# A change to a kernel

A Trainium2 kernel in Tile. Each change is traced through the code before it is run; then its result is given, and at the end why.

## The inputs

From the reference program:

~~~python
D_MODEL = 1024
BATCH = 1
SEQ = 1024
DEPTH = 1
N_Q_HEADS = 8
HEAD_DIM = 64
N_KV_GROUPS = 2
ATTN_WIDTH = N_Q_HEADS * HEAD_DIM
CMP_BLOCK = 32
CMP_STRIDE = 16
CMP_HIDDEN = 256
SEL_BLOCK = 64
SEL_TOPN = 16
WINDOW = 512
Q_BLOCK = 128
LRU_WIDTH = D_MODEL - ATTN_WIDTH
LRU_BLOCKS = 8
LRU_BLOCK_DIM = LRU_WIDTH // LRU_BLOCKS
CONV_WIDTH = 4
LRU_C = 8.0
IN_WIDTH = ATTN_WIDTH + 6 * N_KV_GROUPS * HEAD_DIM + 3 * N_Q_HEADS + 2 * LRU_WIDTH
D_FF = 2816
NORM_EPS = 1e-6
kernel_name = 'hymba_nsa_rglru_macaron_sandwich'
_drawn_inputs = setup_inputs
def setup_inputs(seed: int = 0) -> dict:
    key = jax.random.key(seed)
    keys = iter(jax.random.split(key, 40))
    def nrm(shape, scale):
        return jax.random.normal(next(keys), shape, jnp.float32) * scale
    def gain(n):
        return 1.0 + nrm((DEPTH, n), 0.02)
    D, L = D_MODEL, DEPTH
    u = jax.random.uniform(next(keys), (L, LRU_WIDTH), jnp.float32, minval=0.9, maxval=0.999)
    sig = u ** (1.0 / LRU_C)
    lru_lambda = jnp.log(sig) - jnp.log1p(-sig)
    return {
        'x': nrm((BATCH, SEQ, D), 1.0),
        'ffn1_pre_g': gain(D), 'ffn1_post_g': gain(D),
        'ffn1_w_gate': nrm((L, D, D_FF), D ** -0.5), 'ffn1_w_up': nrm((L, D, D_FF), D ** -0.5),
        'ffn1_w_down': nrm((L, D_FF, D), D_FF ** -0.5),
        'mix_pre_g': gain(D), 'mix_post_g': gain(D),
        'w_in': nrm((L, D, IN_WIDTH), D ** -0.5),
        'cmp_k_pe': nrm((L, CMP_BLOCK, HEAD_DIM), 0.1),
        'cmp_k_w1': nrm((L, CMP_BLOCK * HEAD_DIM, CMP_HIDDEN), (CMP_BLOCK * HEAD_DIM) ** -0.5),
        'cmp_k_w2': nrm((L, CMP_HIDDEN, HEAD_DIM), CMP_HIDDEN ** -0.5),
        'cmp_v_pe': nrm((L, CMP_BLOCK, HEAD_DIM), 0.1),
        'cmp_v_w1': nrm((L, CMP_BLOCK * HEAD_DIM, CMP_HIDDEN), (CMP_BLOCK * HEAD_DIM) ** -0.5),
        'cmp_v_w2': nrm((L, CMP_HIDDEN, HEAD_DIM), CMP_HIDDEN ** -0.5),
        'conv_w': nrm((L, CONV_WIDTH, LRU_WIDTH), CONV_WIDTH ** -0.5),
        'conv_b': nrm((L, LRU_WIDTH), 0.01),
        'lru_w_a': nrm((L, LRU_BLOCKS, LRU_BLOCK_DIM, LRU_BLOCK_DIM), LRU_BLOCK_DIM ** -0.5),
        'lru_b_a': nrm((L, LRU_WIDTH), 0.01),
        'lru_w_x': nrm((L, LRU_BLOCKS, LRU_BLOCK_DIM, LRU_BLOCK_DIM), LRU_BLOCK_DIM ** -0.5),
        'lru_b_x': nrm((L, LRU_WIDTH), 0.01),
        'lru_lambda': lru_lambda,
        'attn_out_g': gain(ATTN_WIDTH), 'lru_out_g': gain(LRU_WIDTH),
        'w_out': nrm((L, D, D), D ** -0.5),
        'ffn2_pre_g': gain(D), 'ffn2_post_g': gain(D),
        'ffn2_w_gate': nrm((L, D, D_FF), D ** -0.5), 'ffn2_w_up': nrm((L, D, D_FF), D ** -0.5),
        'ffn2_w_down': nrm((L, D_FF, D), D_FF ** -0.5),
    }
def setup_inputs(seed=0):
    import zlib
    import numpy as np
    out = dict(_drawn_inputs(seed))
    spreads = {}
    factors = {'ffn1_pre_g': 3.48,
     'ffn1_post_g': 5.428,
     'mix_pre_g': 3.009,
     'mix_post_g': 13.101,
     'cmp_k_pe': 8.0,
     'lru_b_a': 54.135,
     'lru_b_x': 41.422,
     'attn_out_g': 23.895,
     'lru_out_g': 25.622,
     'ffn2_pre_g': 19.656,
     'ffn2_post_g': 36.445,
     'cmp_v_pe': 5.31,
     'conv_b': 4.517}
    for name, (base, spread) in spreads.items():
        noise = np.random.default_rng([zlib.crc32(name.encode()), seed]).standard_normal(out[name].shape)
        drawn = base * np.exp(spread * noise) if base else spread * noise
        out[name] = __import__('jax').numpy.asarray(drawn.astype(out[name].dtype))
    for name, factor in factors.items():
        out[name] = (out[name] * factor).astype(out[name].dtype)
    return out
~~~

## The kernel

This version passes the check below. Parts that the changes do not touch are left out, as marked.

~~~python
from contextlib import ExitStack
import concourse.bass as bass
import concourse.tile as tile
from concourse import mybir
from concourse._compat import with_exitstack
from concourse.masks import make_identity
F32 = mybir.dt.float32
F32R = mybir.dt.float32r
BF16 = mybir.dt.bfloat16
AF = mybir.ActivationFunctionType
OP = mybir.AluOpType
PSUM = bass.MemoryType.PSUM
DRAM = bass.MemoryType.DRAM
D = 1024
T = 1024
HT = 512
DFF = 2816
NH = 8
DH = 64
NC = 63
LRU = 512
EPS = 1e-6
NEG = -1.0e32
CAP = 1.0e28
NP = 11
WR, WH, WS = 4, 6, 6
EARLY = {"1": 5, "2": 11}
SC, AV, PJ, PT_ = 3, 1, 2, 2
SB, PTB = 5, 3
SKEW, LAG = 2, 2
XRES = 2, 3
QUOTA = 8, 15
IDLE = 10
SLOW = 8, 6
BESIDE = dict(rows=5, more=2, res=12, hats=2)
XS, CA, HX = 3, 3, 6
LATE = 5
ESUM = 2
GELU_C = 0.7978845608028654
COL = dict(q=0, kc=512, vc=640, ks=768, vs=896, kw=1024, vw=1152, gl=1280, xr=1304, xg=1816)
@with_exitstack
def layer(ctx: ExitStack, tc: tile.TileContext, I: dict, out: bass.AP):
    nc = tc.nc
    def pool(stack, name, **kw):
        kw.setdefault("reuse_waits", "tile")
        return stack.enter_context(tc.tile_pool(name=name, bufs=1, **kw))
    const = pool(ctx, "const")
    small = pool(ctx, "small")
    wp = pool(ctx, "wp")
    dram = pool(ctx, "dram", space=DRAM, reuse_waits="pool")
    tt = nc.vector.tensor_tensor
    idt = const.tile([128, 128], F32, name="idt")
    make_identity(nc, idt)
    mhalf = const.tile([128, 1], F32, name="mhalf")
    nc.vector.memset(mhalf, -0.5)
    ones = const.tile([128, 1], F32, name="ones")
    nc.vector.memset(ones, 1.0)
    banks = {}
    def psum(stack, name, *groups):
        banks.clear()
        for i, tags in enumerate(groups):
            pl = pool(stack, f"{name}{i}", space=PSUM)
            banks.update({tag: (pl, n) for tag, n in tags.items()})
    def ptile(tag):
        pl, n = banks[tag]
        return pl.tile([128, 512], F32, name=tag, bufs=n)
    turns = {}
    def either(tags=("pa", "pb")):
        turns[tags] = turns.get(tags, -1) + 1
        return ptile(tags[turns[tags] % len(tags)])
    plan = [("ffn1_pre_g", 8), ("mix_pre_g", 8), ("ffn2_pre_g", 8), ("attn_out_g", 4), ("lru_out_g", 4),
            ("conv_b", 4), ("lru_b_a", 4), ("lru_b_x", 4), ("lru_lambda", 4), ("conv_w", 16)]
    PCOL = {}
    par = const.tile([128, 64], F32, name="par")
    def load_params(at, names):
        rows = const.tile([64, 128], F32, name="rows")
        n0 = n1 = at
        for name, n in names:
            src = I[name][0]
            src = src.rearrange("w (k p) -> (w k) p", p=128) if name == "conv_w" else src.rearrange("(k p) -> k p", p=128)
            nc.sync.dma_start(rows[n1 - n0:n1 - n0 + n, :], src)
            PCOL[name] = n1
            n1 += n
        pp = ptile("pa")
        nc.tensor.transpose(pp[:, :n1 - n0], rows[:n1 - n0], idt[:n1 - n0, :n1 - n0])
        nc.vector.tensor_copy(par[:, n0:n1], pp[:, :n1 - n0])
    def pcol(name, k):
        return par[:, PCOL[name] + k:PCOL[name] + k + 1]
    def bcast_row(dst, vec, scale):
        nc.gpsimd.dma_start(dst, bass.AP(tensor=vec.tensor, offset=vec.offset, ap=[[0, 128], [1, D]]))
        if scale != 1.0:
            nc.vector.tensor_scalar(dst, dst, scale, None, op0=OP.mult)
    def stat(name, shape=(128, 1), bufs=8):
        return small.tile(list(shape), F32, name=name, bufs=bufs)
    def rsqrt_mean(ss, n):
        v = stat("v")
        nc.vector.tensor_scalar(v, ss, 1.0 / n, EPS, op0=OP.mult, op1=OP.add)
        r = stat("r")
        nc.gpsimd.tensor_tensor(r, v, mhalf, op=OP.pow)
        return r
    def rms_scale(src, pl):
        junk = pl.tile([128, D], BF16, name="junk", tag="xs", bufs=2)
        ss = stat("ss")
        nc.scalar.activation(junk, src, AF.Square, accum_out=ss)
        return rsqrt_mean(ss, D)
    def split(hi, lo, src, sc=None):
        if sc is None:
            nc.scalar.activation(hi, src, AF.Copy)
            tt(lo, src, hi.bitcast(F32), op=OP.subtract)
        else:
            nc.scalar.activation(hi, src, AF.Copy, scale=sc)
            nc.vector.scalar_tensor_tensor(lo, src, sc, hi.bitcast(F32), op0=OP.mult, op1=OP.subtract)
    def halves(src, n=512, pool_lo=False):
        w = wp.tile([128, 2, 512], F32R, name="wh", bufs=WH)
        hi, lo = w[:, 0, :n], w[:, 1, :n]
        if pool_lo:
            nc.scalar.activation(hi, src, AF.Copy)
            nc.gpsimd.tensor_tensor(lo, src, hi.bitcast(F32), op=OP.subtract)
        else:
            split(hi, lo, src)
        return w
    def raw():
        return wp.tile([128, 2, 512], F32, name="wr", bufs=WR)
    def mm3(p, a, b, start, stop, fresh=True):
        nc.tensor.matmul(p, a[0], b[0], start=start and fresh, stop=False, skip_group_check=not fresh)
        nc.tensor.matmul(p, a[0], b[1], start=False, stop=False, skip_group_check=not fresh)
        nc.tensor.matmul(p, a[1], b[0], start=False, stop=stop, skip_group_check=not fresh)
    def cols(w, k, n=128):
        return w[:, 0, k * n:(k + 1) * n], w[:, 1, k * n:(k + 1) * n]
    def transposed(rows, dt, tag):
        p = ptile(tag) if isinstance(tag, str) else either(tag)
        for t in range(4):
            nc.tensor.transpose(p[:, t * 128:(t + 1) * 128], rows[t][:, dt * 128:(dt + 1) * 128], idt)
        return p
    def then(*gens):
        for g in gens:
            yield from g
    def residual(pl, h, f, g, src, dst, norm, ahead=1):
        x, r = {}, {}
        for n in range(6):
            if n < 4:
                t = n
                x[t] = pl.tile([128, D], F32, name="xres", bufs=ahead)
# ... lines 144 to 155 left out
            yield
    def slow(gen, n):
        for _ in gen:
            for _ in range(n):
                yield
    def run(gen):
        while True:
            try:
                next(gen)
            except StopIteration as e:
                return e.value
    def merge(*gens):
        live = [[g, n, 0, *most] for g, n, *most in gens]
        while live:
            it = min(live, key=lambda v: (v[2] + 0.5) / v[1])
            it[2] += 1
            if it[3:] and it[2] > it[1] or next(it[0], live) is live:
                live.remove(it)
    def rows_of(pl, name):
        return [pl.tile([128, D], F32, name=f"{name}{t}") for t in range(4)]
    hid = dram.tile([7, NP, 128, HT], F32, name="hid")
    hid0 = dram.tile([max(EARLY.values()), 128, HT], F32, name="hid0")
    spill = dram.tile([max(EARLY.values()), 2, 128, HT], F32, name="spill")
    spill_a = dram.tile([4, 128, 2, HT], F32, name="spill_a")
    turn = [0]
    class Ffn:
        def __init__(self, name, gname, wg, wu, wd, gpost, src, dst, norm):
            self.name, self.g = name, gname
            self.Wgu = [I[w][0].rearrange("(k p) f -> p k f", p=128) for w in (wg, wu)]
            self.Wd = I[wd][0].rearrange("(k p) d -> p k d", p=128)
            self.gpost, self.src, self.dst, self.norm = I[gpost][0], src, dst, norm
            self.ahead = None
            self.XH, self.A, self.pair, self.tags = {}, {}, {}, ("pa", "pb")
            self.ttags = self.tags
            self.early_tiles = EARLY[name]
            self.sxa, self.sap, self.sx, self.sxf = (ExitStack() for _ in range(4))
            self.xa = pool(self.sxa, "xa" + name, side="right")
        def open_outputs(self):
            self.ws, self.ap = (pool(self.sap, n + self.name, side="right") for n in ("ws", "ap"))
        def open_rows(self):
            self.xc = pool(self.sx, "xc" + self.name)
            return [self.xc.tile([128, D], F32, name="xrow", tag=f"xh5_{t}") for t in range(4)]
        def open_parts(self):
            self.xb, self.xd = (pool(self.sx, n + self.name) for n in ("xb", "xd"))
            self.xf = pool(self.sxf, "xf" + self.name)
        def sum(self, tp, a, b, op, eng):
            s = tp.tile([128, HT], F32, name="xs", bufs=XS)
            eng.tensor_tensor(s, a, b, op=op)
            return s
        def hat(self, pl, i, k, a):
            x = self.XH[i, k] = pl.tile([128, 2, HT], F32R, name=f"xh{i}_{k}", tag=f"xh{i}_{k}")
            split(x[:, 0], x[:, 1], a)
        def part_tile(self, dt, h):
            if dt < 4:
                return self.xf.tile([128, HT], F32, name=f"x{h}_{dt}")
            if h == 0:
                self.pair[dt] = self.xd.tile([128, 2, HT], F32, name="xp", tag=f"xh7_{dt - 4}")
            return self.pair[dt][:, h]
        def part(self, rows, dt, x, eng=None):
            p = transposed(rows, dt, self.ttags)
            if eng is None:
                nc.scalar.activation(x, p, AF.Copy, scale=pcol(self.g, dt))
            else:
                eng.tensor_scalar(x, p, pcol(self.g, dt), None, op0=OP.mult)
            return x
        def build0(self, rows, tp=None):
            for k in range(4):
                pair = tp.tile([128, 2, HT], F32, name="xt", tag="xres", bufs=XRES[0]) if tp else None
                for dt in (k, k + 4):
                    x = pair[:, dt // 4] if tp else self.part_tile(dt, 0)
                    self.A[dt] = self.part(rows, dt, x, None if dt < 4 else nc.vector)
                if tp:
                    nc.sync.dma_start(spill_a[k], pair)
                self.hat(self.xa, 1, k, self.A[k])
                yield
                self.hat(self.xa, 2, k, self.A[k + 4])
                yield
        def reload(self):
            for k in range(4):
                for dt in (k, k + 4):
                    self.A[dt] = self.part_tile(dt, 0)
                    nc.sync.dma_start(self.A[dt], spill_a[k, :, dt // 4])
        def build1(self, rows):
            A, B = self.A, {}
# ... lines 240 to 259 left out
        def wsum(self, a, b, op, every):
            s = self.ws.tile([128, 512], F32, name="ws", bufs=WS)
            turn[0] += 1
            (nc.vector if turn[0] % every == 0 else nc.gpsimd).tensor_tensor(s, a, b, op=op)
            return s
        def load(self, m, f, js=(0, 1)):
            r = {}
            for j in js:
                r[j] = raw()
                nc.sync.dma_start(r[j].rearrange("p a (k n) -> p (a k) n", k=4),
                                  self.Wgu[m][:, :, (f + j * NP) * 128:(f + j * NP + 1) * 128])
            return r
        def prod_steps(self, i, w, q, start=True):
            w = halves(w)
            for k in range(4):
                mm3(q, cols(w, k), (self.XH[i, k][:, 0], self.XH[i, k][:, 1]), k == 0, k == 3, start)
                yield
        def prod(self, *args):
            run(self.prod_steps(*args))
        def keep(self, name, bufs=2):
            return (self.ap if name == "ca" else self.at).tile([128, HT], F32, name=name, bufs=bufs)
        def place(self, h, j):
            return (self.ap if (h, j) == (0, 0) else self.at).tile([128, HT], F32, name=f"S{h}{j}", bufs=2)
        def out(self, S, m, to, h, j, c):
            if m == 0:
                if (h, j) not in S:
                    S[h, j] = self.place(h, j)
                nc.scalar.activation(S[h, j], c, AF.Silu)
            else:
                tt(S[h, j], S[h, j], c, op=OP.mult)
                if to is not None:
                    nc.sync.dma_start(to, S[h, j])
        def early(self):
            for f in range(self.early_tiles):
                S, q, r = {}, [], {}
                for m in range(2):
                    r[m] = self.ahead if self.ahead and m == 0 else self.load(m, f, (0,))
                    if m == 0:
                        self.ahead = None
                    q.append(either(self.tags))
                    yield from self.prod_steps(1, r[m][0][:, 0], q[m])
                    a = self.keep("ca", CA)
                    nc.scalar.activation(a, q[m], AF.Copy)
                    nc.sync.dma_start(spill[f, m], a)
                for m in range(2):
                    yield from self.prod_steps(2, r[m][0][:, 1], q[m], False)
                    self.out(S, m, hid0[f], 0, 0, q[m])
                    yield
        def unit(self, f, m, S, last):
# ... lines 309 to 340 left out
            self.out(S, m, hid[3, f], 0, 1, x)
            self.prod(7, self.wsum(b22, b12, OP.subtract, ESUM), c, False)
            if m == 0:
                y = S[1, 1] = self.place(1, 1)
            else:
                y = self.keep("cy", 1)
            tt(y, c, p1, op=OP.add)
            self.out(S, m, hid[1, f], 1, 1, y)
            if last:
                tt(e, c, e, op=OP.add)
                c = either(self.tags)
            t4 = self.wsum(b21, t2, OP.subtract, ESUM)
            yield
            self.prod(4, t4, c, last)
            tt(e, c, e, op=OP.add)
            self.out(S, m, hid[0, f], 1, 0, e)
            if m == 0:
                return
            s1, s2, s4 = (self.at.tile([128, HT], F32, name=n) for n in ("s1", "s2", "s4"))
# ... lines 360 to 365 left out
            tt(s4, S[1, 1], s2, op=OP.subtract)
            nc.sync.dma_start(hid[2, f], s4)
        def hidden(self):
            self.at = pool(self.sap, "at" + self.name)
            last = iter(())
            for f in range(NP):
                S = {}
                for m in range(2):
                    u = self.unit(f, m, S, (f, m) == (NP - 1, 1))
                    next(u)
                    run(last)
                    next(u)
                    last = u
            run(last)
        def down(self, under=None, beside=None, last=False):
            for s in (self.sap, self.sx, self.sxa):
                s.close()
            sp, s1, s0, sh, sl = (ExitStack() for _ in range(5))
            if under:
                under()
            rp = pool(sp, "rp" + self.name, side="right")
            f1 = {1: rows_of(pool(s1, "f1" + self.name, side="right"), "f1_")}
            f1[0] = rows_of(pool(s0, "f0" + self.name, side="right"), "f0_")
            self.ws = self.hp = pool(sh, "hp" + self.name)
            self.wl = pool(sl, "wl" + self.name)
            g = rp.tile([128, D], F32, name="gpost")
            bcast_row(g, self.gpost, 0.5)
            def res(h):
                return residual(rp, h, f1[h], g, self.src, self.dst, self.norm)
            self.products(f1, lambda: res(0), beside(f1[0]) if beside else (), Last(self, rp, g) if last else None)
            sl.close()
            sh.close()
            return f1, res(1), sp, s1, s0
        def products(self, f1, done, beside, last):
            Wd = self.Wd
            T2 = [self.wl.tile([128, 512], F32, name=f"t2_{f}") for f in range(NP)]
            def block(r, n, k, j, f):
                nc.sync.dma_start(r[:, n], Wd[:, f + k * NP, j * 512:(j + 1) * 512])
                return r[:, n]
            def blocks(f, *need):
                W = {}
# ... lines 407 to 417 left out
            def xhat(i, f):
                x = self.hp.tile([128, HT], F32, name="hx", bufs=HX)
                nc.sync.dma_start(x, hid[i - 1, f])
                return x
            def mul(acc, x, w, f, start=True):
                for t in range(4):
                    mm3(acc[t], cols(x, t), (w[:, 0], w[:, 1]), f == 0, f == NP - 1, start)
            def L(h, t):
                return f1[h][t][:, 0:512]
            def R(h, t):
                return f1[h][t][:, 512:1024]
            def next_w(b, f):
                return halves(blocks(f, b)[b])
# ... lines 431 to 436 left out
            for f in range(NP):
                W = blocks(f, (0, 0), (0, 1), (1, 1))
# ... lines 439 to 448 left out
            for f in range(NP):
                x = halves(xhat(7, f))
                W = blocks(f, (0, 1), (1, 1))
# ... lines 452 to 454 left out
            for f in range(NP):
                x = halves(xhat(4, f))
                W = blocks(f, (1, 0))
# ... lines 458 to 480 left out
    class Last:
        def __init__(self, ffn, rp, g):
            self.ffn, self.rp, self.g, self.x, self.w = ffn, rp, g, {}, {}
        def ready(self, f, x, w):
            for to, s, n in ((self.x, x, "xl"), (self.w, w, "wl")):
                to[f] = self.ffn.wl.tile([128, 2, 512], F32R, name=f"{n}{f}")
                split(to[f][:, 0], to[f][:, 1], s)
        def rows(self, x, m, acc, late):
            src, dst, g = self.ffn.src, self.ffn.dst, self.g
            head = []
            for t in range(4):
                rs = slice(HT + t * 128, HT + (t + 1) * 128)
                nc.sync.dma_start(x[t], src[rs])
                junk = self.rp.tile([128, D], BF16, name="junk", tag="xs", bufs=2)
                ss = stat("ss")
                nc.scalar.activation(junk[:, 512:], m[t][:, 512:], AF.Square, accum_out=ss)
                v = stat("vl")
                nc.vector.tensor_scalar(v, ss, 1.0 / D, EPS, op0=OP.mult, op1=OP.add)
                nc.gpsimd.tensor_tensor(m[t][:, 512:], m[t][:, 512:], g[:, 512:], op=OP.mult)
                head.append(v)
            for t in range(4):
                p = acc[t]
                for f in late:
                    mm3(p, cols(self.x[f], t), (self.w[f][:, 0], self.w[f][:, 1]), False, f == NP - 1)
                L = m[t][:, :512]
                tt(L, p, L, op=OP.add)
                junk = self.rp.tile([128, D], BF16, name="junk", tag="xs", bufs=2)
                ss, v, r = stat("ss"), stat("v"), stat("r")
                nc.scalar.activation(junk[:, :512], L, AF.Square, accum_out=ss)
                tt(L, L, g[:, :512], op=OP.mult)
# ... lines 511 to 516 left out
    X = I["x"][0]
    h1 = dram.tile([T, D], F32, name="h1")
    h2 = dram.tile([T, D], F32, name="h2")
    dq = [[dram.tile([128, 2, HT], F32, name=f"dq{h}{c}") for c in range(4)] for h in range(2)]
    dy = [[dram.tile([8, 128, 256], F32, name=f"dy{h}{pr}") for pr in range(2)] for h in range(2)]
    dl = [dram.tile([512, HT], F32, name=f"dl{h}") for h in range(2)]
    K2 = {which: dram.tile([128, T], F32, name="d" + which) for which in ("kc", "vc")}
    fps, sr1, sr0 = (ExitStack() for _ in range(3))
    psum(fps, "psf", dict(pa=4), dict(pb=4))
    F1 = Ffn("1", "ffn1_pre_g", "ffn1_w_gate", "ffn1_w_up", "ffn1_w_down", "ffn1_post_g", X, h1, True)
    def load_rows(rows, h):
        for t in range(4):
            nc.sync.dma_start(rows[t], X[h * HT + t * 128:h * HT + (t + 1) * 128])
    def norm_rows(rows):
        for t in range(4):
            r = rms_scale(rows[t], rp)
            nc.vector.tensor_scalar(rows[t], rows[t], r, None, op0=OP.mult)
    load_params(0, plan[:1])
    rows1 = F1.open_rows()
# ... lines 536 to 538 left out
    rows0 = [F1.xb.tile([128, D], F32, name="xrow0", tag=f"xh3_{t}") for t in range(4)]
# ... lines 540 to 542 left out
    norm_rows(rows0)
    run(F1.build0(rows0))
    early = F1.early()
    for _ in range(18):
        next(early)
    norm_rows(rows1)
    sr1.close()
# ... lines 550 to 552 left out
    def to_T(pl, rows, res, tag):
        for dt in range(8):
            p = transposed(rows, dt, tag)
            x = pl.tile([128, 2, HT], F32R, name=f"xT{dt}")
            split(x[:, 0], x[:, 1], p, pcol("mix_pre_g", dt))
            res.append(x)
            yield
# ... lines 560 to 568 left out
    KA = kv.tile([128, 2, 2, T], F32R, name="KA")
    V = kv.tile([128, 8, 2, 2, 128], F32R, name="V")
    KC = kv.tile([128, 2, 64], F32R, name="KC")
    VC = kv.tile([64, 2, 128], F32R, name="VC")
    gates = kv.tile([128, 8, 24], F32, name="gates")
    DS = kv.tile([128, 1024], F32, name="DS")
    DW = kv.tile([128, 640], F32, name="DW")
    DC = kv.tile([128, 128], F32, name="DC")
    qsc = kv.tile([128, 4], F32, name="qsc")
    def tables():
        nc.vector.memset(KC.bitcast(F32)[:, :, 63:64], 0.0)
        nc.vector.memset(VC.bitcast(F32), 0.0)
        for h in range(NH):
            nc.vector.memset(qsc[(h % 2) * 64:(h % 2) * 64 + 64, h // 2:h // 2 + 1], 2.0 ** (h - 2))
        for tl, n, step, base in ((DS, 1024, 1, -896), (DW, 640, 1, -512), (DC, 128, 16, -865)):
            nc.gpsimd.iota(tl, pattern=[[step, n]], base=base, channel_multiplier=-1,
                           allow_small_or_imprecise_dtypes=True)
            nc.gpsimd.affine_select(tl, tl, pattern=[[-step, n]], compare_op=OP.is_ge, fill=NEG, base=-base,
                                    channel_multiplier=1)
        nc.gpsimd.affine_select(DW, DW, pattern=[[1, 640]], compare_op=OP.is_ge, fill=NEG, base=511 - 512,
                                channel_multiplier=-1)
    Win = I["w_in"][0].rearrange("(k p) f -> p k f", p=128)
    def pipeline(tasks):
        def prep(c):
            if c is None:
                return None
            c0, n = c
            r = raw()
            if n < 128:
                nc.sync.dma_start(r[:, 0, :8 * n].rearrange("p (k n) -> p k n", k=8), Win[:, :, c0:c0 + n])
                return halves(r[:, 0, :8 * n], 8 * n, True)
            nc.sync.dma_start(r.rearrange("p a (k n) -> p (a k) n", k=4), Win[:, :, c0:c0 + n])
            return [halves(r[:, a], 512, True) for a in range(2)]
        nxt = prep(tasks[0][0])
        for i, (_, steps) in enumerate(tasks):
            w = nxt
            if i + 1 < len(tasks):
                nxt = prep(tasks[i + 1][0])
            yield from steps(w)
    def at(name, c=0, n=128):
        return COL[name] + c * 128, n
    def chain(p, w, h):
        for dt in range(8):
            mm3(p, cols(w[dt // 4], dt % 4), (xT[h][dt][:, 0], xT[h][dt][:, 1]), dt == 0, dt == 7)
            yield
    def in_cmp(h, which):
        def steps(w):
            p = ptile("pj")
            yield from chain(p, w, h)
            c = ep.tile([128, HT], F32, name="cv")
            nc.scalar.activation(c, p, AF.Copy)
            nc.sync.dma_start(K2[which][:, h * HT:(h + 1) * HT], c)
        return at(which), steps
    def in_key(h, br):
        def steps(w):
            p = ptile("pj")
            yield from chain(p, w, h)
            tl = ep.tile([128, 2, HT], F32R, name="tl", bufs=2)
            split(tl[:, 0], tl[:, 1], p)
            for g in range(2):
                for j in range(2):
                    nc.sync.dma_start(KA.bitcast(F32)[j * 64:(j + 1) * 64, g, br, h * HT:(h + 1) * HT],
                                      tl.bitcast(F32)[g * 64:(g + 1) * 64, j, :])
        return at(("ks", "kw")[br]), steps
    def in_query(h, c):
        def steps(w):
            p = ptile("pj")
            yield from chain(p, w, h)
            tl = ep.tile([128, 2, HT], F32R, name="tl", bufs=2)
            split(tl[:, 0], tl[:, 1], p, qsc[:, c:c + 1])
            nc.sync.dma_start(dq[h][c], tl.bitcast(F32))
        return at("q", c), steps
    def in_val(h, b):
        def steps(w):
            p = ptile("pj")
            yield from chain(p, w, h)
            c = ep.tile([128, HT], F32, name="cv")
            nc.scalar.activation(c, p, AF.Copy)
            yield
            yield
            pt = ptile("pt")
            for t in range(4):
                nc.tensor.transpose(pt[:, t * 128:(t + 1) * 128], c[:, t * 128:(t + 1) * 128], idt)
            pv = pt.rearrange("p (t g d) -> p t g d", t=4, g=2)
            split(V[:, h * 4:h * 4 + 4, b, :, 0:64], V[:, h * 4:h * 4 + 4, b, :, 64:128], pv)
        return at(("vs", "vw")[b]), steps
    def in_gate(h):
        def steps(w):
            p = ptile("pj")
            for dt in range(8):
                mm3(p[:24], cols(w, dt, 24), (xT[h][dt][:, 0], xT[h][dt][:, 1]), dt == 0, dt == 7)
                yield
            c = ep.tile([128, HT], F32, name="cv")
            nc.scalar.activation(c[:24], p[:24], AF.Exp, scale=-1.0)
            yield
            yield
            pt = ptile("pt")
            for t in range(4):
                nc.tensor.transpose(pt[:, t * 24:(t + 1) * 24], c[:24, t * 128:(t + 1) * 128], idt[:24, :24])
            g = gates[:, h * 4:h * 4 + 4].rearrange("p t n -> p (t n)")
            nc.vector.tensor_scalar(g, pt[:, :96], 1.0, None, op0=OP.add)
            nc.vector.reciprocal(g, g)
        return at("gl", 0, 24), steps
    lk = pool(slk, "lk")
    hx = lk.tile([128, 4, 3], F32, name="hx")
    hst = lk.tile([128, 4], F32, name="hst")
    lc = lk.tile([128, 8, 4], F32, name="lc")
    ab, ey, s_, z_, acc_, mx, ncs, cs = (lc[:, i] for i in range(8))
    gw = lk.tile([128, 2, 2, 4, 128], F32R, name="gw")
    ep = pool(sep, "ep")
    def lru_constants(lp):
# ... lines 680 to 683 left out
        nc.scalar.activation(ey, ab, AF.Exp, scale=-1.0)
# ... lines 685 to 697 left out
        for j, name in enumerate(("lru_w_a", "lru_w_x")):
            graw = lp.tile([128, 4, 128], F32, name="asq")
# ... lines 700 to 704 left out
    class Lru:
        def __init__(self, lp, h):
            self.lp, self.h = lp, h
            self.r = lk.tile([128, 4, HT], F32, name="lr")
            self.i, self.xc = (lp.tile([128, 4, HT], F32, name=n) for n in ("li", "lxc"))
            self.xs = {}
        def conv(self, c):
            def steps(w):
                p = ptile("pj")
                yield from chain(p, w, self.h)
                xr = self.lp.tile([128, 3 + HT], F32, name="xr")
                nc.vector.tensor_copy(xr[:, 0:3], hx[:, c])
                nc.scalar.activation(xr[:, 3:], p, AF.Copy)
                nc.vector.tensor_copy(hx[:, c], xr[:, HT:HT + 3])
                xc = self.xc[:, c]
                nc.vector.tensor_scalar(xc, xr[:, 3:], pcol("conv_w", 12 + c), pcol("conv_b", c),
                                        op0=OP.mult, op1=OP.add)
                for w in (2, 1, 0):
                    nc.vector.scalar_tensor_tensor(xc, xr[:, w:w + HT], pcol("conv_w", w * 4 + c), xc,
                                                   op0=OP.mult, op1=OP.add)
                xs = self.xs[c] = (ep if self.h else self.lp).tile([128, 2, HT], F32R, name="tl", bufs=2)
                split(xs[:, 0], xs[:, 1], xc)
            return at("xr", c), steps
        def gate(self, c):
            def steps(_):
                xs = self.xs[c]
                for j, bn, to in ((0, "lru_b_a", self.r), (1, "lru_b_x", self.i)):
                    p = ptile("pj")
                    mm3(p, (gw[:, j, 0, c], gw[:, j, 1, c]), (xs[:, 0], xs[:, 1]), True, True)
                    nc.scalar.activation(to[:, c], p, AF.Identity, bias=pcol(bn, c))
                    yield
            return None, steps
        def scan(self):
# ... lines 738 to 741 left out
            for c in range(4):
# ... lines 743 to 747 left out
                a2 = self.lp.tile([128, HT], F32, name="asq")
# ... lines 749 to 758 left out
        def out(self, c):
            def steps(w):
                p = ptile("pj")
                yield from chain(p, w, self.h)
                gelu(p, (128, HT), lk, self.r[:, c], self.r[:, c])
                nc.sync.dma_start(dl[self.h][c * 128:(c + 1) * 128], self.r[:, c])
            return at("xg", c), steps
    def gelu(p, shape, tp, out_, half):
        sq = tp.tile(list(shape), F32, name="gq")
        nc.scalar.activation(sq, p, AF.Square)
        nc.vector.tensor_scalar(sq, sq, 0.044715, 1.0, op0=OP.mult, op1=OP.add)
        tt(sq, sq, p, op=OP.mult)
        nc.scalar.activation(sq, sq, AF.Tanh, scale=GELU_C)
        nc.vector.scalar_tensor_tensor(sq, sq, 1.0, p, op0=OP.add, op1=OP.mult)
        if half is None:
            nc.vector.tensor_scalar(out_, sq, 0.5, None, op0=OP.mult)
        else:
            nc.vector.scalar_tensor_tensor(out_, half, 0.5, sq, op0=OP.mult, op1=OP.mult)
    def compress(cp, which, pe, w1, w2):
        pr = cp.tile([16, 128], F32, name="pr", bufs=2)
# ... lines 779 to 781 left out
        peT = cp.tile([128, 2, 8], F32, name="peT", bufs=2)
        nc.vector.tensor_copy(peT.rearrange("p a j -> p (a j)"), pp[:, :16])
        yield
        AL = [cp.tile([128, 2, 8, 2 * NC], F32R, name="AL", bufs=2) for _ in range(2)]
        for g in range(2):
            kk = cp.tile([128, T], F32, name="kk")
            for r in range(2):
                nc.sync.dma_start(kk[r * 64:(r + 1) * 64], K2[which][g * 64:(g + 1) * 64])
            for a in range(2):
                A2 = cp.tile([128, 8, NC], F32, name="A2", bufs=2)
# ... lines 792 to 798 left out
        def prep(j):
            r = raw()
            nc.sync.dma_start(r.rearrange("p a (k n) -> p (a k) n", k=2), W1[:, j:j + 4, :])
            return [halves(r[:, x]) for x in range(2)]
# ... lines 803 to 817 left out
        hc = cp.tile([128, 256], F32, name="hc")
        gelu(ph[:2 * NC, :256], (2 * NC, 256), cp, hc[:2 * NC], None)
        hT = cp.tile([128, 2, 2, 128], F32R, name="hT")
        for f in range(2):
            pt = ptile("pt")
# ... lines 823 to 827 left out
        if which == "kc":
            pk = ptile("pt")
            for f in range(2):
                mm3(pk[:64, :2 * NC], cols(w, f, 64), (hT[:, 0, f, :2 * NC], hT[:, 1, f, :2 * NC]), f == 0, f == 1)
            tl = cp.tile([64, 2, 2 * NC], F32R, name="ktl")
# ... lines 833 to 838 left out
                pk = ptile("pt")
# ... lines 840 to 843 left out
    def both(a, b):
        for g in (a, b) + (a,) * 6 + (a, a, b) * 4:
            next(g)
            yield
        yield from a
        yield from b
# ... lines 850 to 872 left out
    def branches(i):
        nsel, nwin = 128 * (i + 1), min(128 * (i + 1), 640)
        return (64, nsel, nwin)
    def front(ap, u):
        h, hd, pr = u["at"]
        g, slope = hd // 4, 2.0 ** -(hd + 1)
        Q = ap.tile([128, 2, 256], F32R, name="Q", bufs=3)
# ... lines 880 to 885 left out
        for br in range(3):
            for k in range(2):
# ... lines 888 to 894 left out
                s = ap.tile([128, w], F32, name=f"s{br}", bufs=SB)
# ... lines 896 to 926 left out
        res = [[(0, 0, 0, 2)]]
# ... lines 928 to 932 left out
    def back(ap, u):
        h, hd, pr = u["at"]
# ... lines 935 to 939 left out
        def values(wi, runs, PT, npart):
            at = 0
            for ri, (br, j, k0, nk) in enumerate(runs):
                lhs = V[:, j, br - 1, g] if br else VC[:, g]
                for y in range(2):
                    nc.tensor.matmul(av[:, k0 * 128:(k0 + nk) * 128], lhs, PT[:npart, y, at:at + nk * 128],
                                     start=(wi == 0 and y == 0),
                                     stop=(wi == len(work) - 1 and ri == len(runs) - 1 and y == 1))
                at += nk * 128
        for wi, runs in enumerate(work):
            pt = ptile("pt")
            PT = ap.tile([128, 2, 512], F32R, name="PT", bufs=PTB)
            npart = 128 if runs[0][0] else 64
            at = 0
            for br, j, k0, nk in runs:
                for k in range(k0, k0 + nk):
                    lo_ = max(0, i0 + k - 4) if br == 2 else 0
                    nc.tensor.transpose(pt[:npart, at:at + 128], S[k, br][:, (j - lo_) * npart:(j - lo_ + 1) * npart],
                                        idt)
                    at += 128
            split(PT[:npart, 0, :at], PT[:npart, 1, :at], pt[:npart, :at])
            late.append((wi, runs, PT, npart))
            if len(late) > LAG:
# ... lines 963 to 965 left out
            values(*v)
        o = ap.tile([128, 256], F32, name="avo", bufs=2)
        nc.scalar.activation(o, av[:, :256], AF.Copy)
        nc.sync.dma_start(dy[h][pr][hd], o)
    def attention(ap, units, filler, quota):
        for n in range(len(units) + SKEW):
            gens = []
            if n < len(units):
                h, _, pr = units[n]["at"]
                gens.append((front(ap, units[n]), sum(-(-m // 512) for k in range(2) for m in branches(h * 4 + pr * 2 + k))))
            if n >= SKEW:
                u = units[n - SKEW]
                gens.append((back(ap, u), len(pieces(u["at"][0] * 4 + u["at"][2] * 2))))
            gens.append((filler, quota, True))
            merge(*gens)
    Wo = I["w_out"][0].rearrange("(k p) d -> p k d", p=128)
    def out_rows(tile_for, h, grp):
        ys = []
        sq = tile_for("sq", [128, HT], F32)
        for f in range(4):
            y = tile_for("y", [128, 2, HT], F32)
            if grp == 0:
                for pr in range(2):
                    for e in range(2):
                        nc.sync.dma_start(y[e * 64:(e + 1) * 64, :, pr * 256:(pr + 1) * 256],
                                          dy[h][pr][2 * f + e].rearrange("(j d) t -> d j t", j=2))
                nc.gpsimd.tensor_tensor(y[:, 0], y[:, 0], y[:, 1], op=OP.add)
            else:
                nc.sync.dma_start(y[:, 0], dl[h][f * 128:(f + 1) * 128])
            yh = tile_for("yh", [128, 2, HT], F32R)
            split(yh[:, 0], yh[:, 1], y[:, 0], pcol(("attn_out_g", "lru_out_g")[grp], f))
            if f == 0:
                nc.scalar.activation(sq, y[:, 0], AF.Square)
            else:
                nc.scalar.activation(y[:, 0], y[:, 0], AF.Square)
                nc.gpsimd.tensor_tensor(sq, sq, y[:, 0], op=OP.add)
            ys.append(yh)
            yield
        return ys, sq
    def out_group(ys, sq, grp, m, first, tag="pj", done=lambda: None):
        ps = ptile(tag)
        for t in range(4):
            nc.tensor.matmul(ps[:, t:t + 1], sq[:, t * 128:(t + 1) * 128], ones, start=True, stop=True)
        ssb = stat("ssb", (128, 4))
        nc.vector.tensor_copy(ssb, ps[:, :4])
        rs = [rsqrt_mean(ssb[:, t:t + 1], 512) for t in range(4)]
        for dh in range(2):
            w = []
            for f in range(0, 4, 2):
                r = raw()
                nc.sync.dma_start(r, Wo[:, grp * 4 + f:grp * 4 + f + 2, dh * 512:(dh + 1) * 512])
                w += [halves(r[:, k]) for k in range(2)]
            for t in range(4):
                p = ptile("pj")
                for f in range(4):
                    mm3(p, cols(ys[f], t), (w[f][:, 0], w[f][:, 1]), f == 0, f == 3)
                    yield
                d = m[t][:, dh * 512:(dh + 1) * 512]
                if first:
                    nc.scalar.activation(d, p, AF.Copy, scale=rs[t])
                else:
                    nc.vector.scalar_tensor_tensor(d, p, rs[t], d, op0=OP.mult, op1=OP.add)
                if dh:
                    done()
    sat0, sat1, som, soy, sm0 = (ExitStack() for _ in range(5))
    ap = pool(sat0, "at0", side="right")
    beside = pipeline(
        [in_val(1, 0), in_val(1, 1), in_gate(1), lru.conv(0), lru.conv(1), lru.gate(0), lru.conv(2), lru.gate(1),
         lru.conv(3), lru.gate(2), in_query(1, 0), lru.gate(3), in_query(1, 1), (None, lambda _: lru.scan()),
         in_query(1, 2), in_query(1, 3)] + [lru.out(c) for c in range(4)])
    attention(ap, [{"at": (0, hd, pr)} for hd in range(NH) for pr in range(2)], beside, QUOTA[0])
    run(beside)
    for s in (slp, sxtb, sep, slk, sat0):
        s.close()
    ap = pool(sat1, "at1")
    F2 = Ffn("2", "ffn2_pre_g", "ffn2_w_gate", "ffn2_w_up", "ffn2_w_down", "ffn2_post_g", h2, out, False)
    def res(h, m):
        return residual(om, h, m, gm, h1, h2, True, XRES[h])
    def post_gain():
        g = om.tile([128, D], F32, name="gpost")
        bcast_row(g, I["mix_post_g"][0], 1.0)
        return g
    om = pool(som, "om", side="right")
    gm = post_gain()
    m0 = rows_of(pool(sm0, "m0", side="right"), "m")
    nth = {"yh": 0, "y": 0, "sq": 0}
    def in_hats(kind, shape, dt):
        nth[kind] += 1
        tag = {"yh": f"xh1_{nth[kind] % 4}", "y": f"xh2_{nth[kind] % 2 * 2}", "sq": "xh2_1"}[kind]
        return F2.xa.tile(shape, dt, name=kind, tag=tag)
    def beside_attention():
        for grp in (1, 0):
            ys, sq = yield from out_rows(in_hats, 0, grp)
            for _ in range(IDLE):
                yield
            yield from out_group(ys, sq, grp, m0, grp == 1)
        yield from slow(res(0, m0), SLOW[0])
        F2.tags = F2.ttags = ("pj",)
        yield from slow(F2.build0(m0, om), SLOW[1])
        sm0.close()
        som.close()
        F2.open_outputs()
        yield from early
    early = F2.early()
    beside = beside_attention()
    attention(ap, [{"at": (1, hd, pr)} for hd in range(NH) for pr in range(2)], beside, QUOTA[1])
    sat1.close()
    skv.close()
    m1 = F2.open_rows()
    om = pool(som, "om1", side="right")
    gm = post_gain()
    oy = pool(soy, "oy")
    def in_own(kind, shape, dt):
        return oy.tile(shape, dt, name=kind, bufs=dict(yh=8, y=4, sq=2)[kind])
    def go(gen, n):
        while True:
            try:
                next(gen)
            except StopIteration as e:
                return e.value
            for _ in range(n):
                next(beside, None)
    F2.tags = ("sc",)
    group1 = out_group(*go(out_rows(in_own, 1, 1), BESIDE["rows"]), 1, m1, True, "pt")
    next(group1)
    rows = go(out_rows(in_own, 1, 0), BESIDE["more"])
    run(group1)
    last = res(1, m1)
    run(out_group(*rows, 0, m1, False, "pt", lambda: next(last)))
    run(last)
    for _ in range(BESIDE["res"]):
        next(beside, None)
    som.close()
    soy.close()
    F2.open_parts()
    F2.reload()
    F2.ttags = ("pt", "pj")
    go(F2.build1(m1), BESIDE["hats"])
    run(beside)
    eps_.close()
    fps = ExitStack()
    psum(fps, "psg", dict(pa=4), dict(pb=4))
    F2.tags = ("pa", "pb")
    F2.hidden()
    _, _, srp, sf1, sf0 = F2.down(last=True)
    for st in (sf0, sf1, srp):
        st.close()
    fps.close()
_INS = ['x', 'ffn1_pre_g', 'ffn1_post_g', 'ffn1_w_gate', 'ffn1_w_up', 'ffn1_w_down', 'mix_pre_g', 'mix_post_g',
        'w_in', 'cmp_k_pe', 'cmp_k_w1', 'cmp_k_w2', 'cmp_v_pe', 'cmp_v_w1', 'cmp_v_w2', 'conv_w', 'conv_b',
        'lru_w_a', 'lru_b_a', 'lru_w_x', 'lru_b_x', 'lru_lambda', 'attn_out_g', 'lru_out_g', 'w_out',
        'ffn2_pre_g', 'ffn2_post_g', 'ffn2_w_gate', 'ffn2_w_up', 'ffn2_w_down']
def kernel(**inputs):
# ... lines 1119 to 1123 left out
    for name in _INS:
        a = np.ascontiguousarray(inputs[name])
        arrays["in_" + name] = a
        aps[name] = nc.dram_tensor("in_" + name, a.shape, mybir.dt.from_np(a.dtype), kind="ExternalInput").ap()
    out = nc.dram_tensor("out_0", (1, T, D), F32, kind="ExternalOutput").ap()
# ... lines 1129 to 1133 left out
~~~

## The check

Each version is built for the chip and then run in the instruction-level simulator with its race detector on. The run must end, and the outputs must be finite and agree with the reference within bounds. A version can fail by a data race, a semaphore race, a deadlock, NaN or inf, wrong values, a read of memory that it has not written, or a refusal by the build. The simulator fills memory that was never written with NaN and refuses most reads of bytes that still belong to an earlier tile. Tile gives a tile its slot at its first write; tiles of one tag take their slots in the order in which the code first writes them, while other ready work may be reordered; a deadlock over slots is found when the kernel is built.

## Change 1, to the kernel above

~~~diff
--- before.py
+++ after.py
@@ -32,7 +32,7 @@
 QUOTA = 8, 15
 IDLE = 10
 SLOW = 8, 6
-BESIDE = dict(rows=5, more=2, res=12, hats=2)
+BESIDE = dict(rows=6, res=16, hats=3)
 XS, CA, HX = 3, 3, 6
 LATE = 5
 ESUM = 2
@@ -191,7 +191,9 @@
             self.sxa, self.sap, self.sx, self.sxf = (ExitStack() for _ in range(4))
             self.xa = pool(self.sxa, "xa" + name, side="right")
         def open_outputs(self):
-            self.ws, self.ap = (pool(self.sap, n + self.name, side="right") for n in ("ws", "ap"))
+            self.ap = pool(self.sap, "ap" + self.name, side="right")
+        def open_sums(self):
+            self.ws = pool(self.sap, "ws" + self.name, side="right")
         def open_rows(self):
             self.xc = pool(self.sx, "xc" + self.name)
             return [self.xc.tile([128, D], F32, name="xrow", tag=f"xh5_{t}") for t in range(4)]
@@ -366,6 +368,7 @@
             tt(s4, S[1, 1], s2, op=OP.subtract)
             nc.sync.dma_start(hid[2, f], s4)
         def hidden(self):
+            self.open_sums()
             self.at = pool(self.sap, "at" + self.name)
             last = iter(())
             for f in range(NP):
@@ -518,7 +521,8 @@
     h1 = dram.tile([T, D], F32, name="h1")
     h2 = dram.tile([T, D], F32, name="h2")
     dq = [[dram.tile([128, 2, HT], F32, name=f"dq{h}{c}") for c in range(4)] for h in range(2)]
-    dy = [[dram.tile([8, 128, 256], F32, name=f"dy{h}{pr}") for pr in range(2)] for h in range(2)]
+    dy = [[dram.tile([2, 64, 2, HT], F32, name=f"dy{h}{f}") for f in range(4)] for h in range(2)]
+    dm = [dram.tile([128, D], F32, name=f"dm{t}") for t in range(4)]
     dl = [dram.tile([512, HT], F32, name=f"dl{h}") for h in range(2)]
     K2 = {which: dram.tile([128, T], F32, name="d" + which) for which in ("kc", "vc")}
     fps, sr1, sr0 = (ExitStack() for _ in range(3))
@@ -966,7 +970,8 @@
             values(*v)
         o = ap.tile([128, 256], F32, name="avo", bufs=2)
         nc.scalar.activation(o, av[:, :256], AF.Copy)
-        nc.sync.dma_start(dy[h][pr][hd], o)
+        for j in range(2):
+            nc.sync.dma_start(dy[h][hd // 2][hd % 2, :, j, pr * 256:(pr + 1) * 256], o[j * 64:(j + 1) * 64])
     def attention(ap, units, filler, quota):
         for n in range(len(units) + SKEW):
             gens = []
@@ -983,12 +988,9 @@
         ys = []
         sq = tile_for("sq", [128, HT], F32)
         for f in range(4):
-            y = tile_for("y", [128, 2, HT], F32)
+            y = tile_for("y", [128, 2 - grp, HT], F32)
             if grp == 0:
-                for pr in range(2):
-                    for e in range(2):
-                        nc.sync.dma_start(y[e * 64:(e + 1) * 64, :, pr * 256:(pr + 1) * 256],
-                                          dy[h][pr][2 * f + e].rearrange("(j d) t -> d j t", j=2))
+                nc.sync.dma_start(y, dy[h][f].rearrange("e d j t -> (e d) j t"))
                 nc.gpsimd.tensor_tensor(y[:, 0], y[:, 0], y[:, 1], op=OP.add)
             else:
                 nc.sync.dma_start(y[:, 0], dl[h][f * 128:(f + 1) * 128])
@@ -1002,13 +1004,8 @@
             ys.append(yh)
             yield
         return ys, sq
-    def out_group(ys, sq, grp, m, first, tag="pj", done=lambda: None):
-        ps = ptile(tag)
-        for t in range(4):
-            nc.tensor.matmul(ps[:, t:t + 1], sq[:, t * 128:(t + 1) * 128], ones, start=True, stop=True)
-        ssb = stat("ssb", (128, 4))
-        nc.vector.tensor_copy(ssb, ps[:, :4])
-        rs = [rsqrt_mean(ssb[:, t:t + 1], 512) for t in range(4)]
+    def out_group(ys, sq, grp, put, tag="pj"):
+        rs = []
         for dh in range(2):
             w = []
             for f in range(0, 4, 2):
@@ -1020,14 +1017,29 @@
                 for f in range(4):
                     mm3(p, cols(ys[f], t), (w[f][:, 0], w[f][:, 1]), f == 0, f == 3)
                     yield
-                d = m[t][:, dh * 512:(dh + 1) * 512]
-                if first:
-                    nc.scalar.activation(d, p, AF.Copy, scale=rs[t])
-                else:
-                    nc.vector.scalar_tensor_tensor(d, p, rs[t], d, op0=OP.mult, op1=OP.add)
-                if dh:
-                    done()
-    sat0, sat1, som, soy, sm0 = (ExitStack() for _ in range(5))
+                if not rs:
+                    ps = ptile(tag)
+                    for i in range(4):
+                        nc.tensor.matmul(ps[:, i:i + 1], sq[:, i * 128:(i + 1) * 128], ones, start=True, stop=True)
+                    ssb = stat("ssb", (128, 4))
+                    nc.vector.tensor_copy(ssb, ps[:, :4])
+                    rs = [rsqrt_mean(ssb[:, i:i + 1], 512) for i in range(4)]
+                put(t, dh, p, rs[t])
+    def onto(m, first, done=lambda: None):
+        def put(t, dh, p, r):
+            d = m[t][:, dh * 512:(dh + 1) * 512]
+            if first:
+                nc.scalar.activation(d, p, AF.Copy, scale=r)
+            else:
+                nc.vector.scalar_tensor_tensor(d, p, r, d, op0=OP.mult, op1=OP.add)
+            if dh:
+                done()
+        return put
+    def aside(t, dh, p, r):
+        o = F2.keep("ca", CA)
+        nc.scalar.activation(o, p, AF.Copy, scale=r)
+        nc.sync.dma_start(dm[t][:, dh * 512:(dh + 1) * 512], o)
+    sat0, sat1, som, soy, sm0, so1 = (ExitStack() for _ in range(6))
     ap = pool(sat0, "at0", side="right")
     beside = pipeline(
         [in_val(1, 0), in_val(1, 1), in_gate(1), lru.conv(0), lru.conv(1), lru.gate(0), lru.conv(2), lru.gate(1),
@@ -1053,18 +1065,28 @@
         nth[kind] += 1
         tag = {"yh": f"xh1_{nth[kind] % 4}", "y": f"xh2_{nth[kind] % 2 * 2}", "sq": "xh2_1"}[kind]
         return F2.xa.tile(shape, dt, name=kind, tag=tag)
+    def in_own(pl, yhs):
+        return lambda kind, shape, dt: pl.tile(shape, dt, name=kind, bufs=dict(yh=yhs, y=2, sq=1)[kind])
+    def some(gen, n):
+        for _ in range(n):
+            next(gen, None)
+            yield
     def beside_attention():
         for grp in (1, 0):
             ys, sq = yield from out_rows(in_hats, 0, grp)
             for _ in range(IDLE):
                 yield
-            yield from out_group(ys, sq, grp, m0, grp == 1)
+            yield from out_group(ys, sq, grp, onto(m0, grp == 1))
         yield from slow(res(0, m0), SLOW[0])
         F2.tags = F2.ttags = ("pj",)
         yield from slow(F2.build0(m0, om), SLOW[1])
         sm0.close()
         som.close()
         F2.open_outputs()
+        ys, sq = yield from out_rows(in_own(pool(so1, "o1", side="right"), 4), 1, 1)
+        yield from some(early, IDLE)
+        yield from out_group(ys, sq, 1, aside)
+        so1.close()
         yield from early
     early = F2.early()
     beside = beside_attention()
@@ -1072,11 +1094,11 @@
     sat1.close()
     skv.close()
     m1 = F2.open_rows()
+    for t in range(4):
+        nc.sync.dma_start(m1[t], dm[t])
     om = pool(som, "om1", side="right")
     gm = post_gain()
     oy = pool(soy, "oy")
-    def in_own(kind, shape, dt):
-        return oy.tile(shape, dt, name=kind, bufs=dict(yh=8, y=4, sq=2)[kind])
     def go(gen, n):
         while True:
             try:
@@ -1086,12 +1108,8 @@
             for _ in range(n):
                 next(beside, None)
     F2.tags = ("sc",)
-    group1 = out_group(*go(out_rows(in_own, 1, 1), BESIDE["rows"]), 1, m1, True, "pt")
-    next(group1)
-    rows = go(out_rows(in_own, 1, 0), BESIDE["more"])
-    run(group1)
     last = res(1, m1)
-    run(out_group(*rows, 0, m1, False, "pt", lambda: next(last)))
+    run(out_group(*go(out_rows(in_own(oy, 4), 1, 0), BESIDE["rows"]), 0, onto(m1, False, lambda: next(last)), "pt"))
     run(last)
     for _ in range(BESIDE["res"]):
         next(beside, None)
~~~

### Trace

1. The diff in order.
- `BESIDE`: `rows=6, res=16, hats=3`, and `more` is removed.
- `open_outputs` opens only `ap`. `ws` moves to `open_sums`, called first in `hidden`.
- `dy` becomes per-head-pair `[2, 64, 2, HT]` DRAM tiles. New `dm` holds four `[128, D]` DRAM tiles.
- `back` stores `o` with two DMAs.
- `out_rows`: `y` is `[128, 2 - grp, HT]`, loaded by one DMA when `grp == 0`.
- `out_group`: the sum-of-squares tile `ps` is taken after the first product tile `p`, and `put` replaces the inline writes.
- `onto` and `aside` are the two forms of `put`. `aside` uses tag `ca` and writes `dm`.
- `in_own` now takes a pool, and `some` is added.
- `beside_attention`: out_rows, ten steps of `early`, out_group with `aside`, then `so1.close()`.
- Tail: `m1` is loaded from `dm`, and only group 0 is computed there.

2. `dy` indices. The old load put `dy[h][pr][2f+e]` row `(j d)`, column t, at `y[e*64+d, j, pr*256+t]`. For hd=5, pr=1, j=1 the new store writes `dy[h][2][1, :, 1, 256:512]` from `o[64:128]`, which is [64, 256] on both sides. The load `"e d j t -> (e d) j t"` has strides 65536 and 1024 for e and d, so they merge, and f=2, e=1 lands on partitions 64 to 127. The values match the old layout. For h=0 and h=1 alike, group 0 is read in the code after its `attention` has written everything.

3. `y` with `grp == 1` is [128, 1, 512], and only `y[:, 0]` is touched by the square, the split and the load. In `in_hats` it shares `xh2_0`/`xh2_2` with larger tiles, and a tag takes its largest size. Closed.

4. Does `beside` get past `so1.close()` before `om1` and the `dm` loads? The filler gets 15 steps per round over 16+2 rounds, 270 in all.
- h=0: 2 × (4 + 10 + 32) = 92.
- `res` shows one yield per n in the printed tail: 6 × 8 = 48, giving 140. Lines inside `residual` are left out.
- `build0`: 8 × 6 = 48, giving 188.
- New part: 4 + 10 + 32 = 46, giving 234.

By the visible yields, the close comes at step 235, inside 270. `dm` is then fully written before it is read, and the right-side stack order holds.

5. Space on the right above `xa` while `o1` is open: `ca` 3×2 KiB, `S00` 2×2 KiB, `yh` 4×4 KiB, `y` 2×2 KiB, `sq` 2 KiB, which is 32768 bytes. The pools just closed held `m0` 16384, `gpost` 4096, `xres` 8192 and `xs` 4096, also 32768 bytes in the printed tiles. There is no growth over that point. `ws` opens later on top of `ap`. `early` never calls `wsum`. Whether `build1` does is in left-out lines.

6. PSUM slots where `early` is paused. `F2.tags` is `("pj",)`. The constants are SC, AV, PJ, PT_ = 3, 1, 2, 2, which sum to the eight banks, so `pj` has two slots (the `psum` call itself is left out). The ten steps of `some(early, IDLE)` run as follows:
- 1 to 4: q[0] takes `pj`, `prod_steps(1, …)`.
- 5 to 8: q[1] takes `pj`.
- 9 and 10: `prod_steps(2, r[0][0][:, 1], q[0], False)`, k=0 and k=1. Its `halves` tile, call it wA, is written.

At the pause q[0] still lacks k=2, k=3 and its Silu. q[1] lacks all four products of `prod_steps(2)`, whose `halves` tile, call it wB, has not been created.

7. `out_group(ys, sq, 1, aside)` then takes its default `tag="pj"`. The first trip creates four `wh` tiles w0 to w3, then `p = ptile("pj")`, call it p0. After its four `mm3` calls comes `ps = ptile(tag)`, again `pj`, and only then `put`. The `pj` first-write order is therefore q0, q1, p0, ps, p1, p2, p3, and so on.

Can p0 get a slot? Later ready work may be reordered ahead. The two remaining `mm3` calls on q[0] need only wA and existing `XH` tiles, and the Silu needs a free `S00` slot. So q[0] can be released and p0 placed. This suspicion alone does not give a hang.

8. Can `ps` get a slot? It needs either p0 or q[1] released.
- p0 is released after `nc.scalar.activation(o, p, AF.Copy, scale=r)`. Its `r` comes from `ssb`, which is copied from `ps`. That exit waits on `ps` itself.
- q[1] is released after its `prod_steps(2)`, which needs wB.

9. Can wB be written early? `wh` has WH = 6 slots, first-written in code order. After wA come w0 to w3 for dh=0, then w4 to w7 for dh=1, and wB only when `early` resumes after `out_group` is exhausted. w0 to w3 are each read by all four t trips of dh=0, so they stay live until p3 is accumulated. With wA released, the two other slots go to w4 and w5. w6 then needs one of w0 to w3.
- p3 needs p1 and p2 before it, and these follow `ps` in the `pj` order.
- The chain is: `ps` waits for q[1], q[1] for wB, wB for w7 and w6, w6 for w0, w0 for p3, p3 for `ps`.

Every link is a slot count, a first-write order or a product's read of its `wh` tile, so reordering ready work does not break it. `wr` (four slots) adds nothing needed here.

10. Does the same code hang elsewhere?
- For h=0, `early` has not started, so p0 and `ps` take the two `pj` slots, rs is computed and both drain.
- In the tail, `ps` uses `pt`. `beside` has done 46 steps of `early` by then, 2 × 18 + 10, again paused holding two `pj` tiles, but `go(out_rows(...), 6)` runs 24 more steps first. These finish that f, and later ones use `sc`.
- In the old flow, 82 steps (4 × 18 + 10) ended at the same phase, followed by 20 steps before any `pj` product. No `out_group` met a half-finished pair of q tiles. The new call in `beside_attention` is the first that does.

11. Same-engine hazards of the additions: `aside` copies PSUM to SBUF on ScalarE and stores by DMA, with tracked tiles throughout. `ca` has three slots, and its earlier tiles are stored before the pause. Nothing racing is found.

12. Weighing: the layout change, `dm`, the step count and the space all close on the printed lines. The cycle of steps 8 and 9 depends only on PJ=2 and WH=6 and holds on every schedule. The expected first failure is a slot deadlock found while the kernel is being built, before any value is computed.

Verdict before the run: it deadlocks (chance of passing: 5 in 100).

### Result

The version deadlocked.

~~~text
DeadlockException: Deadlock detected!
Tile wh_12398 (needed by I-12399, InstActivation from kernel.py::108) is waiting for a slot of tag 'wh' (without tag= or offset=, a tile's tag is its name) of pool 'wp' (bufs=6); all of that tag's slots are held by wh_12117, wh_12120, wh_12125, wh_12128, wh_12390, wh_12393.
Tile wr_12920 (needed by I-12921, InstDMACopy from kernel.py::271) is waiting for a slot of tag 'wr' (without tag= or offset=, a tile's tag is its name) of pool 'wp' (bufs=4); all of that tag's slots are held by wr_12032, wr_12396, wr_12744, wr_12783.
Tile pj_12184 (needed by I-12185, InstMatmult from kernel.py::1023) is waiting for a slot of tag 'pj' (without tag= or offset=, a tile's tag is its name) of pool 'pse1' (bufs=2); all of that tag's slots are held by pj_12034, pj_12131.
If the tiles on a line above must be live at the same time, raise bufs= for their tag or give some of them another tag.
  line 1147, in kernel: with tile.TileContext(nc, schedule_with_timeline_sim=True) as tc:
~~~

## Trying a fix

Steps 6, 8 and 9 found it. `pj_12184` fits `ps`; its slots are held by `pj_12034`, likely q[1], and `pj_12131`, likely p0. `wh_12398` fits w6, blocked by w0 to w3 and `wh_12390`, `wh_12393`. The `wr_12920` line follows. `early` must pause with no pair open.

~~~diff
--- before.py
+++ after.py
@@ -1085,5 +1085,5 @@
         F2.open_outputs()
         ys, sq = yield from out_rows(in_own(pool(so1, "o1", side="right"), 4), 1, 1)
-        yield from some(early, IDLE)
+        yield from some(early, 18)
         yield from out_group(ys, sq, 1, aside)
         so1.close()
~~~

One f of `early` has 4 + 4 + 5 + 5 = 18 yields, so both q tiles get their last product and exit before `out_group` takes p0 and `ps`. By the visible yields `so1.close()` moves from step 235 to 243, inside 270; 46 steps of `early` still precede the tail. Slot counts and space stay equal. Left-out lines, such as the body of `build1` now that `ws` opens late, could hide a second fault. Chance of passing: 77 in 100.

The patched version passed the check.

The run confirms that a pause at the end of an f removes the deadlock; the patched version was not run on a chip. The patch cures the fault and keeps the whole change; eight steps of `early` now come before `out_group` instead of after it. Passing `"pt"` there, as the tail does, is another place to mend, untested. The sentence "`early` must pause with no pair open" is too strong: by the visible yields the old flow met its first `out_group` in the tail with an `sc` pair open. In this cycle `q[1]` matters because it holds a `pj` slot and waits for wB, which comes behind the `wh` tiles of `out_group`.

## Why change 1 failed

Tile's rule decides: tiles of one tag are first written in code order, so a tile written later in the code cannot take a slot ahead of a waiting earlier one. Before the change, `ps` was taken and copied to `ssb` ahead of every product in `out_group`, so no product of the same call held a `pj` slot that `ps` was still waiting for. The tail also gave `ps` the tag `pt`.

On a chip. The build stops while the instructions are being ordered, so no program exists and nothing reaches a chip.

The trace in hindsight. Steps 8 and 9 decided it. Step 7 was right that `q[0]` could be released, since only one early tile is still listed.

Step 10's "No `out_group` met a half-finished pair of q tiles" is false: by its own counts the old flow reached its first `out_group` in the tail after 82 + 20 = 102 steps of `early`, 5 × 18 + 12, with an `sc` pair unfinished. The new call is the first to meet an unfinished pair that holds `pj` slots.

Step 12's "depends only on PJ=2 and WH=6" is false too. The cycle also depends on the pause after ten steps and on `ps` drawing from `pj`; with both constants unchanged, 18 steps pass.

Step 4 counted one yield per `n` in `residual`, whose body is partly left out; the deadlock does not depend on that total.

To carry over. When a generator is paused so that another can take PSUM tiles of the same tag, count which of its tiles are still undrained at that exact step, and check whether draining them needs a slot, of any tag, that the new code claims first. Where a helper tile shares its tag with a product whose drain needs it, and is taken after that product, two slots of the tag must be able to come free before either of the two drains.
